# A change to a kernel

A Trainium2 kernel in raw Bass. Each change is traced through the code before it is run; then its result is given, and at the end why.

## The inputs

From the reference program:

~~~python
D_MODEL = 1024
BATCH = 1
SEQ = 256
DEPTH = 1
LRU_W = 256
LRU_BLOCKS = 4
LRU_BLOCK_W = LRU_W // LRU_BLOCKS
LRU_C = 8.0
CONV_W = 4
MLSTM_HEADS = 4
MLSTM_HEAD_DIM = 64
MLSTM_W = MLSTM_HEADS * MLSTM_HEAD_DIM
MLSTM_CHUNK = 64
SB_HEADS = 4
SB_HEAD_DIM = 64
SB_W = SB_HEADS * SB_HEAD_DIM
SB_BLOCK = 128
FF = ((8 * D_MODEL // 3 + 255) // 256) * 256
EPS = 1e-6
SPLIT_SIZES = (LRU_W, LRU_W, 2 * MLSTM_W, MLSTM_W, MLSTM_W, MLSTM_HEADS, MLSTM_HEADS,
               SB_W, SB_W, SB_W, D_MODEL, D_MODEL, D_MODEL)
IN_COLS = sum(SPLIT_SIZES)
MIX_WIDTH = D_MODEL
HEAD_DIM = 64
A_WIDTH = D_MODEL // 4
B_WIDTH = D_MODEL // 2
C_WIDTH = D_MODEL // 4
A_HEADS = A_WIDTH // HEAD_DIM
B_HEADS = B_WIDTH // HEAD_DIM
C_GROUPS = C_WIDTH // HEAD_DIM
IN_COLS_2 = 2 * A_WIDTH + 3 * B_WIDTH + 2 * C_WIDTH
CHUNK = 128
MOBA_BLOCK = 256
MOBA_TOPK = 3
Q_BLK = 64
CONV_WIDTH = 31
MEM_LEN = 256
X_HEADS = 4
X_HEAD_DIM = D_MODEL // X_HEADS
D_FF = 4 * D_MODEL
def setup_inputs(seed=0):
    out = dict(first_inputs(seed))
    for name, value in second_inputs(seed + 1).items():
        if name != "x":
            out[name + "_2"] = value
    return out
def setup_inputs(seed=0):
    import zlib
    import numpy as np
    out = dict(_drawn_inputs(seed))
    spreads = {}
    factors = {'norm_mix_g': 3.277,
     'lru_ba': 8.0,
     'lru_bx': 8.0,
     'mlstm_ig_b': 8.0,
     'norm_ffn_g': 3.388,
     'gate_ln_g_2': 3.015,
     'gate_ln_b_2': 7.552,
     'b_s_2': 5.675,
     'b_dw_2': 2.877,
     'conv_gn_b_2': 5.012}
    for name, (base, spread) in spreads.items():
        noise = np.random.default_rng([zlib.crc32(name.encode()), seed]).standard_normal(out[name].shape)
        drawn = base * np.exp(spread * noise) if base else spread * noise
        out[name] = __import__('jax').numpy.asarray(drawn.astype(out[name].dtype))
    for name, factor in factors.items():
        out[name] = (out[name] * factor).astype(out[name].dtype)
    return out
~~~

## The kernel

This version passes the check below. Parts that the changes do not touch are left out, as marked.

~~~python
from contextlib import ExitStack
import math
import concourse.bass as bass
from concourse import mybir
P = 128
T = 256
TT = T // P
D = 1024
KD = D // P
F1 = 2816
F2 = 4096
NB = 512
# ... lines 13 to 36 left out
def plan_weights(w):
    groups, chunks = [], {}
    def add(key, src, row0, kts, cols, view):
        ids = []
        per = GROUP // view
        for k in range(0, kts, per):
            nk = min(per, kts - k)
            dmas = [(src, row0 + k * P, nk, d, c, n) for d, c, n in cols]
            groups.append((dmas, view, nk, max(d + n for d, _, n in cols)))
            ids.append((len(groups) - 1, list(range(k, k + nk))))
        chunks[key] = ids
    win = w["w_in"]
    for key, cols in (("lru", [(0, 0, 512)]), ("qk", [(0, 512, 512)]), ("ifsv", [(0, 1536, 8), (8, 2056, 256)]),
                      ("vo", [(0, 1024, 512)]), ("sqk", [(0, 1544, 512)])):
        add(key, win, 0, KD, cols, NB)
# ... lines 52 to 55 left out
    for key, row in (("wo_top", 0), ("wo_bottom", 4 * P)):
        for c in range(2):
            add((key, c), w["w_o"], row, 4, [(0, c * NB, NB)], NB)
# ... lines 59 to 64 left out
    def add_kv(c):
        add(("kv", c), w["w_xkv_2"], 0, KD, [(0, c * NB, NB)], NB)
    add_kv(0)
    for key, c in (("zc", 2048), ("q2", 512), ("k2", 1024), ("za", 0), ("v2", 1536)):
        add(key, w["w_in_2"], 0, KD, [(0, c, NB)], NB)
    for c in range(1, 3):
        add_kv(c)
    for key, row in (("mix_top", 0), ("mix_bottom", 4 * P)):
        for c in range(2):
            add((key, c), w["w_out_2"], row, 4, [(0, c * NB, NB)], NB)
# ... lines 75 to 85 left out
    return groups, chunks
class Semaphores:
    def __init__(self, new):
# ... lines 89 to 171 left out
        self.post_sum = new("post_sum")
# ... lines 173 to 201 left out
        self.w_used = new("w_used")
# ... lines 203 to 214 left out
        self.zg = new("zg")
# ... lines 216 to 226 left out
def two_blocks(nc, w, out):
    groups, chunks = plan_weights(w)
    n_groups = len(groups)
    ctx = ExitStack()
    with ctx:
# ... lines 232 to 289 left out
        s_k = carve(2, T)
        s_v = carve(TT, T)
        if_tok = carve(TT, 8)
        cols = carve(2, TT, 4)
        MEM = top[0]
        m_e = carve(4, DIAG)
        m_tmp = carve(TT, T)
        rows = carve(6, T)
        neg_tri_r, neg_one_r = (arena_r[:, top[0] + i * P:top[0] + (i + 1) * P] for i in range(2))
        neg_tri = carve(P)
        neg_one = carve(P)
        carve(4, P)
        gate_w = carve(2, 2, P)
        ones4 = carve(T)
        era = top[0]
        lru_x = carve(2, T + 3)
        lru_g = carve(2, T)
        m_x = carve(4, T + 3)
        m_x_used = m_x[:, :, 0:T].rearrange("p (a b) s -> p a b s", b=2)
        m_qk = gates[:, :, 2 * NB:3 * NB].rearrange("p a (b s) -> p a b s", b=2)
        top1 = top[0]
        top[0] = era
        sb_a = carve(4, DIAG)
        top[0] = max(top[0], top1)
        m_row = nc.dram_tensor("m_row", (4, T), F32, kind="Internal").ap()
        m_rows = y[:, 2:6, :]
        sb_high = [in2(arena_r[:, 6 * T + t * 3 * D + 2 * D:6 * T + t * 3 * D + 2 * D + 2 * DIAG]) for t in range(TT)]
        sb_low = [in2(arena_r[:, MEM + 4 * DIAG + 2 * T + t * 2 * DIAG:MEM + 4 * DIAG + 2 * T + (t + 1) * 2 * DIAG])
                  for t in range(TT)]
        l_r, l_i, l_u, l_a = (gates[:, :, 2 * D + i * T:2 * D + (i + 1) * T] for i in range(4))
        l_s, xa = (gates[:, :, D + NB + i * T:D + NB + (i + 1) * T] for i in range(2))
        mem = arena[:, MEM:MEM + TT * D].rearrange("p (t d) -> p t d", t=TT)
        mem_t = flat(xn[:, :, :]).rearrange("p (k t) -> p k t", k=KD)
        x_t = arena[:, SHARE - TT * 3 * D:SHARE - TT * 3 * D + KD * T].rearrange("p (k t) -> p k t", k=KD)
        share_1 = [arena[:, SHARE + i * NB:SHARE + (i + 1) * NB] for i in range(4)]
        share_2 = [flat(s_v)] + [arena[:, era + i * NB:era + (i + 1) * NB] for i in range(3)]
        top[0] = 0
        h_act = carve(2 * T)
        h_tmp = carve(2 * T)
        h_val = carve(2 * T)
        h_low = [carve(2 * T) for _ in range(2)]
        top[0] = 0
        spatial_t = carve(4, P)
        k_high = rounded(4, T)
        k_mem = carve(4, T)
        v_high = [rounded(TT, NB)]
        v_low = [rounded(TT, NB)]
        attn = top[0]
        sc = carve(8, DIAG)
        pt = carve(4, DIAG)
        q2 = carve(4, T)
        k2 = carve(4, T)
        v2 = carve(TT, NB)
        zg = carve(TT, NB)
        vn = carve(TT, T)
        dist = carve(DIAG)
        glu = carve(2, T + DW_TAPS - 1)
        cv = carve(2, T)
        cx = carve(2 * T)
        cs = carve(2 * T)
        ln_g = carve(T)
        ln_b = carve(T)
        top[0] = attn
        post_junk = carve(TT, D)
        top[0] = attn
        x_p = carve(4, TT, T)
        x_pt_high = rounded(4, TT, T)
        x_pt_low = rounded(4, TT, T)
        v_high.append(rounded(TT, NB))
        v_low.append(rounded(TT, NB))
        x_q = carve(4, T)
        wide = ctx.enter_context(nc.psum_tensor("wide", [P, 4, NB], F32))
        bank = [wide[:, i, :] for i in range(4)]
        bank += [ctx.enter_context(nc.psum_tensor(f"bank{i}", [P, NB], F32)) for i in range(4, 8)]
        sem = Semaphores(lambda name: ctx.enter_context(nc.semaphore(name)))
        FINE = len(chunks["lru"]) + 1
        first_in = [ctx.enter_context(nc.semaphore(f"first_in{k}")) for k in range(4 * FINE)]
        x_t_in = [ctx.enter_context(nc.semaphore(f"x_t_in{i}")) for i in range(2)]
        raw_in = [ctx.enter_context(nc.semaphore(f"raw_in{s}")) for s in range(RAW)]
        def first(tiles, kt):
            return part(tiles, kt // 4)[:, kt % 4, :]
        def arrived(g):
            return 16 * sum(len(groups[i][0]) for i in range(g % RAW, g + 1, RAW) if i >= FINE)
        pool_groups = {g for key in ("q2", "k2", "za", "v2", ("kv", 1), ("kv", 2)) for g, _ in chunks[key]}
        def by_pool(g):
            return g % 2 == 1 and g in pool_groups
        def low_sem(g):
            return sem.low_by_pool if by_pool(g) else sem.low_by_dve
        def before(g):
            return sum(by_pool(i) == by_pool(g) for i in range(g + 1))
        def part(tiles, g):
            _, view, nk, width = groups[g]
            return tiles[g % len(tiles)][:, :].rearrange("p (k n) -> p k n", n=view)[:, 0:nk, 0:width]
        def split_of(kt, is_mem):
            if is_mem:
                return hid_h[kt // 4][:, kt % 4, :], hid_l[kt // 4][:, kt % 4, :]
            k = slice(kt % 2 * T, (kt % 2 + 1) * T)
            return act_hl[:, kt // 2, 0, k], act_hl[:, kt // 2, 1, k]
        def both_of(kt):
            return act_hl[:, kt // 2, :, kt % 2 * T:(kt % 2 + 1) * T]
        def wide_of(b, low_part):
            return wide[:, 2 * b:2 * b + 2, low_part * T:(low_part + 1) * T]
        BRANCH_ORDER = (0, 0), (0, 1), (1, 0), (2, 0), (1, 1), (2, 1)
        def branch_of(b):
            return (hid1_h[b], hid1_l[b]) if b < 2 else (in2(act_hl[:, 2, 0, :]), in2(act_hl[:, 2, 1, :]))
        def hidden_of(c, first_ffn):
            return (hid1_h[c % 2], hid1_l[c % 2]) if first_ffn else (hid_h[c % 2], hid_l[c % 2])
        def col(name, i=0):
            return vec[:, VEC_OFF[name] + i:VEC_OFF[name] + i + 1]
        def f32(ap):
            return ap.bitcast(F32)
        def rep_2():
            return rep[:, :].unsqueeze(1).broadcast_to([P, 2, T])
        TURN_BANK = (4, 5, 6, 7), (5, 6, 7, 4)
        NORM_GAIN = ["norm_mix_g", "norm_ffn_g", "pre_mix_g_2", "mem_g_2", "pre_x_g_2", "pre_ffn_g_2"]
        X_READY_END = 4 + 4 + 2 + 5 * TT
        FINAL, POST = 6, 7
        SQRT_2_PI = math.sqrt(2 / math.pi)
        block = ctx.enter_context(nc.Block())
        class Count:
            def __init__(self):
                self.steps, self.counts, self.used, self.pairs = 0, {}, 0, 0
            def seen(self, name, n=1):
                self.counts[name] = self.counts.get(name, 0) + n
                return self.counts[name]
            def step(self):
                self.steps += 1
                return self.steps
            def pair(self, back=0):
                i = 2 * ((self.pairs - 1 - back) % 2)
                return bank[i], bank[i + 1]
            def groups_of(self, key, mode):
                for g, kts in chunks[key]:
                    yield g, kts
                    self.used += 1
                self.pairs += {"W": 2, "S": 2, "F": 0}.get(mode, 1)
        @block.sync
        def _(sp):
            for g, (dmas, view, nk, width) in enumerate(groups):
                if g == FINE - 1:
                    sp.dma_start(x[:, :, :], w["x"].rearrange("(t p) d -> p t d", p=P)).then_inc(sem.x_in, 16)
                if g == FINE + 1:
                    sp.dma_start(if_bias[:, :], w["if_bias"]).then_inc(sem.bias_in, 16)
                    sp.dma_start(gate_w, w["gate_w"]).then_inc(sem.gate_w, 16)
                if g == chunks[("gate", 1)][0][0]:
                    sp.wait_ge(sem.m_stab, 1)
                    sp.dma_start(m_row, rows[0:4, 4, :]).then_inc(sem.m_row, 16)
                    sp.wait_ge(sem.m_row, 16)
                    sp.dma_start(m_rows, m_row.partition_broadcast(P)).then_inc(sem.m_row, 16)
                if g >= RAW:
                    sp.wait_ge(low_sem(g - RAW), before(g - RAW))
                tile = part(raw, g)
                if g < FINE:
                    (src, row, n, d, c, cw), = dmas
                    for k in range(n):
                        sp.dma_start(tile[:, k, :], src[row + k * P:row + (k + 1) * P, c:c + cw])\
                          .then_inc(first_in[g * n + k], 16)
                        if g < 2 and k % 2 and g * n + k + 1 < KD:
                            k0 = g * n + k + 1
                            sp.dma_start(x_t[:, k0:k0 + 2, :], w["x_t"][:, k0:k0 + 2, :]).then_inc(first_in[k0], 16)
                    continue
                for src, row, n, d, c, cw in dmas:
                    sp.dma_start(tile[:, 0:n, d:d + cw],
                                 src[row:row + n * P, c:c + cw].rearrange("(k p) n -> p k n", p=P))\
                      .then_inc(raw_in[g % RAW], 16)
            for t in range(TT):
                for c in range(2):
                    sp.wait_ge(sem.x_ready, X_READY_END - 2 * TT + 1 + 2 * t + c)
                    sp.dma_start(out[t * P:(t + 1) * P, c * NB:(c + 1) * NB], x[:, t, c * NB:(c + 1) * NB])\
# ... lines 459 to 461 left out
        def _(pool):
            me = Count()
            split = [0]
            def split_low(upto):
                while split[0] < min(upto, n_groups):
# ... lines 467 to 471 left out
                    if g >= SPLIT:
                        pool.wait_ge(sem.w_used, g - SPLIT + 1)
# ... lines 474 to 556 left out
            def post_norm(i):
                for t in range(TT):
                    pool.wait_ge(sem.post_sum, me.seen("post_sum", 3 - 2 * t))
                    rsqrt(POST + i, t, True)
            def ahead_of(key, mode):
                for g, _ in chunks[key]:
                    split_low(g + LEAD + 1)
# ... lines 564 to 574 left out
            ahead_of("q2", "C")
            ahead_of("k2", "C")
            ahead_of("za", "T")
            ln_rstd()
            ahead_of("v2", "T")
            ahead_of(("kv", 1), "C")
            ahead_of(("kv", 2), "T")
# ... lines 582 to 587 left out
        def _(act):
# ... lines 589 to 592 left out
            def split_high(upto):
                while split[0] < min(upto, n_groups):
# ... lines 595 to 599 left out
                    if g >= SPLIT:
                        act.wait_ge(sem.w_used, g - SPLIT + 1)
# ... lines 602 to 646 left out
            def norm_split(n):
                for q in range(4):
                    if n == 1:
                        act.wait_ge(sem.w_used, me.used - 2 if q < 2 else me.used)
                    elif n != 3 and q == 0:
                        act.wait_ge(sem.w_used, me.used - (n in (2, 4)))
# ... lines 653 to 661 left out
            def split_tile(t, quarters=range(4)):
                if t:
                    act.wait_ge(sem.w_used, me.used)
# ... lines 665 to 672 left out
            def hidden_tok():
                for t, b in enumerate(me.pair()):
                    if t:
                        act.wait_ge(sem.w_used, me.used)
# ... lines 677 to 702 left out
            def copy_pair(d0, d1, done, scale=1.0, func=ACT.Copy):
                act.wait_ge(sem.w_used, me.used)
# ... lines 705 to 710 left out
            def gate_in(c):
                if c >= 3:
                    act.wait_ge(sem.y_a, 1)
                act.wait_ge(sem.w_used, me.used)
# ... lines 715 to 717 left out
            def ifsv_in():
                act.wait_ge(sem.w_used, me.used)
# ... lines 720 to 722 left out
            def vo_in():
                act.wait_ge(sem.w_used, me.used)
# ... lines 725 to 792 left out
            def high_of_branch(b):
                act.wait_ge((sem.y_a, sem.y_b, sem.y_c)[b], 1)
                if b == 2:
                    act.wait_ge(sem.w_used, me.used)
                f(flat(branch_of(b)[0]), flat(y[:, 2 * b:2 * b + 2, :]), ACT.Copy).then_inc(sem.act_h, 1)
            def turn_merged(c):
                act.wait_ge(sem.w_used, me.used - (3, 1)[c])
# ... lines 800 to 803 left out
            def hidden_low():
                act.wait_ge(sem.w_used, me.used)
# ... lines 806 to 814 left out
            def hidden2(c):
# ... lines 816 to 821 left out
                act.wait_ge(sem.w_used, me.used)
# ... lines 823 to 827 left out
            def za_in():
                act.wait_ge(sem.w_used, me.used)
# ... lines 830 to 839 left out
            def qk2_in(i):
                d = (q2, k2)[i]
                copy_pair(d[:, 0:2, :], d[:, 2:4, :], sem.qk2_in, (0.125, 1.0)[i])
            def zc_in():
                act.wait_ge(sem.w_used, me.used)
# ... lines 845 to 877 left out
            def post_in(c, tiles=range(TT)):
                for t in tiles:
# ... lines 880 to 882 left out
                    else:
                        act.wait_ge(sem.w_used, me.used)
                    square(b[:, :], t, c, post_junk[:, t, c * NB:(c + 1) * NB], sem.post_sum)
            def post_acc():
                for t in range(TT):
                    act.wait_ge(sem.ffn_scale, t + 1)
                    for c in range(2):
                        if c == 0:
                            act.wait_ge(sem.tile0_used, me.seen("tile0_used"))
                        elif t == 1:
                            act.wait_ge(sem.w_used, me.used)
                        f(post_junk[:, t, c * NB:(c + 1) * NB], bank[4 + 2 * t + c][:, :], ACT.Square,
                          scale=inv[:, TT + t:TT + t + 1], accum_out=sums[:, t, c:c + 1]).then_inc(sem.post_sum, 1)
                    k = 2 * (POST + 2) + t
                    act.wait_ge(sem.post_sum, 8 + 2 * t + 2)
# ... lines 898 to 911 left out
            def x_out(i):
                if i == 0:
                    act.wait_ge(sem.w_used, me.used)
# ... lines 915 to 917 left out
            def ahead_of(key, mode, hold=False):
                for g, _ in me.groups_of(key, mode):
                    if not (hold and g == chunks[key][-1][0]):
                        split_high(g + LEAD + 1)
            def ahead_of_half(key, i):
                split_high(chunks[key][i][0] + LEAD + 1)
                me.used += 1
                me.pairs += i
# ... lines 926 to 934 left out
            ahead_of("lru", "C")
            rep_out()
            vectors()
            ahead_of("qk", "C")
            ahead_of("ifsv", "T")
            ifsv_in()
            ahead_of_half("vo", 0)
            if_rows()
            ahead_of_half("vo", 1)
            vo_in()
            lru_gates()
            ahead_of("sqk", "C")
            mlstm_cols()
            ahead_of_half(("gate", 0), 0)
            mlstm_qk()
            ahead_of_half(("gate", 0), 1)
# ... lines 951 to 968 left out
            ahead_of_half(("gate", 5), 0)
            rep_out(7)
            norm_split(3)
            ahead_of_half(("gate", 5), 1)
# ... lines 973 to 984 left out
            for c in range(n1 + 1):
                if c < n1:
                    ahead_of(("up1", c), "S" if c >= 2 else "C")
# ... lines 988 to 993 left out
            ahead_of_half(("kv", 0), 0)
            norm_stat(2)
            ahead_of_half(("kv", 0), 1)
# ... lines 997 to 999 left out
            ahead_of("zc", "C")
            zc_in()
            ahead_of("q2", "C")
            qk2_in(0)
            ahead_of("k2", "C")
            qk2_in(1)
            ahead_of("za", "T")
            moba_exp(0)
            ahead_of_half("v2", 0)
            za_in()
            ahead_of_half("v2", 1)
            moba_scale(0)
            moba_exp(1)
            copy_pair(v2[:, 0, :], v2[:, 1, :], sem.v2_in)
            ahead_of_half(("kv", 1), 0)
            moba_turned(0)
            ahead_of_half(("kv", 1), 1)
# ... lines 1017 to 1019 left out
            ahead_of(("kv", 2), "T")
# ... lines 1021 to 1033 left out
            ahead_of(("kv", 3), "T")
# ... lines 1035 to 1037 left out
            ahead_of(("xq", 0), "C")
            xq_high()
            ahead_of_half(("xq", 1), 0)
            x_exp(0)
            ahead_of_half(("xq", 1), 1)
# ... lines 1043 to 1046 left out
            ahead_of_half(("xo", 0), 0)
            x_out(1)
            ahead_of_half(("xo", 0), 1)
# ... lines 1050 to 1063 left out
            ahead_of_half(("up2", 1), 0)
            hidden_turned()
            ahead_of_half(("up2", 1), 1)
# ... lines 1067 to 1069 left out
            for c in range(2, n2 + 1):
                if c < n2:
                    ahead_of(("up2", c), "S" if c >= 2 else "C")
# ... lines 1073 to 1077 left out
        def _(dve):
# ... lines 1079 to 1082 left out
            def split_low(upto):
                while split[0] < min(upto, n_groups):
# ... lines 1085 to 1089 left out
                    if g >= SPLIT:
                        dve.wait_ge(sem.w_used, g - SPLIT + 1)
# ... lines 1092 to 1154 left out
            def up_low(j):
                g = chunks[("up2", 0)][1][0]
                if j == 0:
                    dve.wait_ge(sem.w_high, g + 1 - FINE)
                    dve.wait_ge(sem.w_used, g - SPLIT + 1)
# ... lines 1160 to 1177 left out
            def scaled_in(dst, done, scale, scale_1=None):
                dve.wait_ge(sem.w_used, me.used)
# ... lines 1180 to 1302 left out
            def merge(i):
# ... lines 1304 to 1308 left out
                else:
                    dve.wait_ge(sem.w_used, chunks[("branch", b)][0][0] + 1)
# ... lines 1311 to 1331 left out
            def wait_tile(t, split):
                if split and t == 0:
                    dve.wait_ge(sem.tile0_used, me.seen("tile0_used"))
                else:
                    dve.wait_ge(sem.w_used, me.used)
# ... lines 1337 to 1353 left out
            def hidden1(c):
# ... lines 1355 to 1357 left out
                else:
                    dve.wait_ge(sem.w_used, me.used)
# ... lines 1360 to 1420 left out
                dve.wait_ge(sem.mixed, me.seen("mixed"))
                for t in range(TT):
                    for h in range(4):
                        d = slice(h * 64, h * 64 + 64)
                        ins = stt(vn[:, t, d], bank[5][:, t * T + h * 64:t * T + h * 64 + 64], col("b_s_2", h),
                                  zg[:, t, d], ADD, MUL)
                    ins.then_inc(sem.ya2_tok, 1)
            def moba_scores(i):
                if i == 0:
                    dve.wait_ge(sem.dist, me.seen("dist", 2))
                for h in range(4 * i, 4 * i + 4):
                    dve.wait_ge(sem.mo_s, me.seen("mo_s"))
                    stt(sc[:, h, :], dist, 2.0 ** -(h + 1), bank[4 + h % 4][:, 0:DIAG], MUL, ADD)\
                        .then_inc(sem.mo_sc, 1)
                dve.wait_ge(sem.mo_sc, me.seen("mo_sc", 4))
                r = slice(4 * i, 4 * i + 4)
                for t, (a, n) in enumerate(((0, P), (P, 2 * P))):
                    dve.tensor_reduce(neg_max[:, 8 * t + 4 * i:8 * t + 4 * i + 4], sc[:, r, a:a + n], AX.X, MAX,
                                      negate=True).then_inc(sem.mo_max, 1)
            def moba_norm(i):
                dve.wait_ge(sem.mo_p, me.seen("mo_p", 4))
                for t in range(TT):
                    k = 8 * t + 4 * i
                    ins = dve.reciprocal(soft[:, k:k + 4], soft[:, k:k + 4])
                ins.then_inc(sem.mo_r, 1)
            def zc_in():
                dve.memset(glu[:, :, 0:DW_TAPS - 1], 0.0).then_inc(sem.dve_step, 1)
                dve.wait_ge(sem.dve_step, me.step())
                dve.wait_ge(sem.zc_t, me.seen("zc_t"))
                stt(glu[:, :, DW_TAPS - 1:], in2(cs), 1.0, in2(me.pair()[0][:, :]), ADD, MUL).then_inc(sem.zc_in, 1)
                dve.wait_ge(sem.zc_in, me.seen("zc_in"))
            def conv_dw(first, end):
                conv(cv, glu, range(first, end), lambda j, c: dw[:, 2 * j + c:2 * j + c + 1], 2, 0)
            def conv_bias():
                for c in range(2):
                    ts(cv[:, c, :], cv[:, c, :], 0.5, col("b_dw_2", c), MUL, ADD).then_inc(sem.conv_done, 1)
                dve.wait_ge(sem.conv_done, me.seen("conv_done", 2))
            def group_mean():
                dve.wait_ge(sem.gn_mean, me.seen("gn_mean"))
                tt(cx, flat(cv), bank[6][:, :], SUB).then_inc(sem.dve_step, 1)
                dve.wait_ge(sem.dve_step, me.step())
                tt(cs, cx, cx, MUL).then_inc(sem.gn_sq, 1)
            def group_norm():
                dve.wait_ge(sem.gn_sd, me.seen("gn_sd"))
                dve.reciprocal(cs, cs).then_inc(sem.dve_step, 1)
                dve.wait_ge(sem.dve_step, me.step())
                tt(cx, cx, cs, MUL).then_inc(sem.dve_step, 1)
                dve.wait_ge(sem.dve_step, me.step())
                for c in range(2):
                    a = cx[:, c * T:(c + 1) * T]
                    ts(a, a, col("conv_gn_g_2", c), col("conv_gn_b_2", c), MUL, ADD).then_inc(sem.gn_z, 1)
            def group_silu():
                dve.wait_ge(sem.gn_t, me.seen("gn_t"))
                stt(cx, cs, 1.0, cx, ADD, MUL).then_inc(sem.gn_y, 1)
            def group_norm_low():
                dve.wait_ge(sem.act_h, me.seen("act_h"))
                stt(act_hl[:, 3, 1, :], cx, 0.5, f32(act_hl[:, 3, 0, :]), MUL, SUB).then_inc(sem.act_hl, 1)
            def gain(b, t, c):
                dve.wait_ge(sem.post_sum, me.seen("post_sum"))
                if c == 0 and t == 0:
                    dve.wait_ge(sem.row_in, me.seen("row_in", 16))
                cut = slice(c * NB, (c + 1) * NB)
                tt(xn[:, t, cut], b[:, :], row_g[:, cut], MUL).then_inc(sem.zg, 1)
            def add_normed(i, t, halves=(0, 1)):
                if halves[0] == 0:
                    dve.wait_ge(sem.zg, me.seen("zg", 3 - 2 * t))
                    dve.wait_ge(sem.rstd, me.seen("rstd"))
                k = 2 * (POST + i) + t
                for cut in [slice(h * NB, (h + 1) * NB) for h in halves] if i else (slice(0, D),):
                    stt(x[:, t, cut], xn[:, t, cut], rstd[:, k:k + 1], x[:, t, cut], MUL, ADD).then_inc(sem.x_ready, 1)
            def post_first():
                for t, b in enumerate(me.pair()):
                    gain(b, t, 0)
            def post_last(i, then=None):
                for t, b in enumerate(me.pair()):
                    gain(b, t, 1)
                    if t and then:
                        then()
                    add_normed(i, t)
            def post_acc():
                for t in range(TT):
                    k = 2 * (POST + 2) + t
                    for c in range(2):
                        dve.wait_ge(sem.post_sum, me.seen("post_sum"))
                        if c == 0 and t == 0:
                            dve.wait_ge(sem.row_in, me.seen("row_in", 16))
                        cut = slice(c * NB, (c + 1) * NB)
                        stt(xn[:, t, cut], bank[4 + 2 * t + c][:, :], inv[:, t:t + 1], row_g[:, cut], MUL, MUL)\
                            .then_inc(sem.zg, 1)
                        if c == 0:
                            ts(var[:, k:k + 1], sums[:, t, 0:1], EPS, None, ADD).then_inc(sem.left_sum, 1)
                    dve.wait_ge(sem.zg, me.seen("zg", 2))
                    dve.wait_ge(sem.post_sd, t + 1)
                    dve.reciprocal(rstd[:, k:k + 1], rstd[:, k:k + 1]).then_inc(sem.dve_step, 1)
                    dve.wait_ge(sem.dve_step, me.step())
                    for c in range(2):
                        cut = slice(c * NB, (c + 1) * NB)
                        stt(x[:, t, cut], xn[:, t, cut], rstd[:, k:k + 1], x[:, t, cut], MUL, ADD)\
                            .then_inc(sem.x_ready, 1)
            def kv_low(c, pair):
                for i, b in enumerate(pair):
                    dve.wait_ge(sem.kv_in, 2 * c + i + 1)
                    if c == 0:
                        tt(hid1_h[i][:, :, :], in2(b[:, :]), f32(k_high[:, 2 * i:2 * i + 2, :]), SUB).then_inc(sem.x_low, 1)
                    else:
                        tt(v_low[c - 2][:, i, :], b[:, :], f32(v_high[c - 2][:, i, :]), SUB).then_inc(sem.x_low, 1)
            def xq_low():
                for i, b in enumerate(me.pair()):
                    dve.wait_ge(sem.x_high, me.seen("x_high"))
                    k = slice(2 * i, 2 * i + 2)
                    stt(hid_l[0][:, k, :], in2(b[:, :]), 1 / 16, f32(hid_h[0][:, k, :]), MUL, SUB).then_inc(sem.xq_in, 1)
            def xq_plain():
                dve.wait_ge(sem.w_used, me.used)
                for i, b in enumerate(me.pair()):
                    ts(x_q[:, 2 * i:2 * i + 2, :], in2(b[:, :]), 1 / 16, None, MUL).then_inc(sem.xq_in, 1)
            def x_turned(i):
                for h in (2 * i, 2 * i + 1):
                    dve.wait_ge(sem.x_high, me.seen("x_high"))
                    tt(flat(x_pt_low[:, h, :, :]), bank[4 + h][:, :], f32(flat(x_pt_high[:, h, :, :])), SUB)\
                        .then_inc(sem.x_low, 1)
            def x_max(i):
                if i == 0:
                    dve.wait_ge(sem.rstd, me.seen("rstd", TT))
                for h in (2 * i, 2 * i + 1):
                    m = neg_max[:, 2 * h:2 * h + 2]
                    dve.wait_ge(sem.x_s, me.seen("x_s"))
                    dve.tensor_reduce(m, in2(bank[4 + h][:, :]), AX.X, MAX, negate=True).then_inc(sem.dve_step, 1)
                    dve.wait_ge(sem.dve_step, me.step())
                    tt(m, m, rstd[:, 8:8 + TT], MUL).then_inc(sem.x_max, 1)
            def x_norm(i):
                for h in (2 * i, 2 * i + 1):
                    dve.wait_ge(sem.x_p, me.seen("x_p"))
                    dve.reciprocal(soft[:, 2 * h:2 * h + 2], soft[:, 2 * h:2 * h + 2]).then_inc(sem.dve_step, 1)
                    dve.wait_ge(sem.dve_step, me.step())
                    for t in range(TT):
                        ins = ts(x_p[:, h, t, :], x_p[:, h, t, :], soft[:, 2 * h + t:2 * h + t + 1], None, MUL)
                    ins.then_inc(sem.x_n, 1)
            def ahead_of(key, mode, hold=False):
                for g, _ in me.groups_of(key, mode):
                    if not (hold and g == chunks[key][-1][0]):
                        split_low(g + LEAD + 1)
            def ahead_of_half(key, i):
                split_low(chunks[key][i][0] + LEAD + 1)
                me.used += 1
                me.pairs += i
            setup()
            for kt in range(KD):
                first_split(kt)
                first_low(kt)
            for kt in range(KD, 4 * FINE):
                first_low(kt)
            norm_diag(0)
            ahead_of("lru", "C")
            rep_wait()
            scaled_in((lru_x[:, :, 3:], lru_g), sem.lru_in, 1.0)
            ahead_of_half("qk", 0)
            lru_conv()
            ahead_of_half("qk", 1)
            scaled_in((m_x[:, 0:2, 3:], m_x[:, 2:4, 3:]), sem.qk_in, 1.0)
            ahead_of("ifsv", "T")
            ahead_of_half("vo", 0)
            if_rows()
            mlstm_conv(range(0, 1))
            ahead_of_half("vo", 1)
            mlstm_conv(range(1, 4))
            ahead_of_half("sqk", 0)
            mlstm_cols()
            ahead_of_half("sqk", 1)
            scaled_in((s_q, s_k), sem.sqk_in, 0.125, 1.0)
            ahead_of_half(("gate", 0), 0)
            mlstm_qk()
            ahead_of_half(("gate", 0), 1)
            lru_input()
            mlstm_scores()
            ahead_of(("gate", 1), "T")
            lru_scan()
            mlstm_out()
            lru_out()
            ahead_of(("gate", 2), "T")
            sb_scores()
            ahead_of_half(("gate", 3), 0)
            sb_masks()
            sb_halves()
            ahead_of_half(("gate", 3), 1)
            for b in range(2):
                low_of_branch(b)
            ahead_of(("gate", 4), "T")
            norm_diag(3)
            ahead_of_half(("gate", 5), 0)
            scale_mem()
            norm_split(3)
            ahead_of_half(("gate", 5), 1)
            low_of_branch(2)
            merge(0)
            split_low(me.used + LEAD + 1)
            merge(1)
            merge(2)
            split_low(me.used + LEAD + 2)
            merge(3)
            merge(4)
            turn_merged(0)
            merge(5)
            for b in range(3):
                ahead_of(("branch", b), "W", hold=True)
            ahead_of(("wo_top", 0), "T")
            turn_merged(1)
            ahead_of(("wo_top", 1), "T")
            for c in range(2):
                ahead_of(("wo_bottom", c), "T", hold=c == 1)
                add_x(c, (lambda: norm_split(1, (0, 1))) if c == 1 else None)
            split_low(me.used + LEAD)
            norm_split(1, (2, 3))
            norm_diag(1)
            n1 = F1 // 256
            for c in range(n1 + 1):
                if c < n1:
                    ahead_of(("up1", c), "S" if c >= 2 else "C")
                    if c == 0:
                        rep_wait()
                    hidden1(c)
                if c >= 1:
                    ahead_of(("down1", c - 1), "F")
            add_acc()
            final_norm()
            scale_x()
            ahead_of_half(("kv", 0), 0)
            norm_split(2)
            ahead_of_half(("kv", 0), 1)
            kv_low(0, me.pair())
            ahead_of("zc", "C")
            zc_in()
            ahead_of("q2", "C")
            conv_dw(0, 8)
            ahead_of("k2", "C")
            conv_dw(8, 17)
            ahead_of("za", "T")
            moba_scores(0)
            conv_dw(17, 20)
            moba_norm(0)
            ahead_of("v2", "T")
            conv_dw(20, 24)
            za_in()
            moba_scores(1)
            ln_apply()
            conv_dw(24, 28)
            ahead_of(("kv", 1), "C")
            moba_norm(1)
            conv_dw(28, DW_TAPS)
            conv_bias()
            ahead_of(("kv", 2), "T")
            low_of_bank(1, b=bank[4])
            spatial()
            group_mean()
            low_of_bank(0, b=bank[7])
            kv_low(2, me.pair())
            group_norm()
            ahead_of(("mix_top", 0), "T")
            group_silu()
            group_norm_low()
            ahead_of(("mix_top", 1), "T")
            low_of_bank(2, b=bank[5])
            ahead_of(("mix_bottom", 0), "T")
            post_first()
            ahead_of(("mix_bottom", 1), "T")
            post_last(0)
            ahead_of(("kv", 3), "T")
            norm_split(4)
            kv_low(3, me.pair())
            ahead_of(("xq", 0), "C")
            xq_low()
            ahead_of_half(("xq", 1), 0)
            x_max(0)
            x_norm(0)
            me.used += 1
            me.pairs += 1
            xq_plain()
            x_turned(0)
            x_max(1)
            x_norm(1)
            x_out(0)
            x_turned(1)
            split_low(me.used + LEAD)
            ahead_of_half(("xo", 0), 0)
            x_out(1)
            ahead_of_half(("xo", 0), 1)
            post_first()
            split_low(me.used + LEAD + 1)
            me.used += 2
            me.pairs += 1
            gain(me.pair()[0], 0, 1)
            add_normed(1, 0)
            up_low(0)
            split_tile(0, (0, 1))
            up_low(1)
            gain(me.pair()[1], 1, 1)
            split_tile(0, (2, 3))
            add_normed(1, 1, (0,))
            up_low(2)
            up_low(3)
            add_normed(1, 1, (1,))
            split_tile(1, (0, 1))
            split_low(me.used + LEAD + 1)
            split_tile(1, (2, 3))
            dve.wait_ge(sem.rstd, me.seen("rstd", TT))
            ahead_of(("up2", 0), "T")
            hidden_tok()
            ahead_of_half(("up2", 1), 0)
            hidden_turned()
            ahead_of_half(("up2", 1), 1)
            hidden2(1)
            ahead_of(("down2", 0), "F")
            n2 = F2 // NB
            for c in range(2, n2 + 1):
                if c < n2:
                    ahead_of(("up2", c), "S" if c >= 2 else "C")
                    hidden2(c)
                if c >= 1:
                    ahead_of(("down2", c - 1), "F")
            post_acc()
        @block.tensor
        def _(pe):
            me = Count()
            def mm(dst, lhs, rhs, start=True, stop=True, loose=True):
                return pe.matmul(dst, lhs, rhs, start=start, stop=stop, skip_group_check=loose)
            def mm3(dst, lhs_h, lhs_l, rhs_h, rhs_l, start, stop):
                mm(dst, lhs_l, rhs_h, start, False)
                mm(dst, lhs_h, rhs_l, False, False)
                return mm(dst, lhs_h, rhs_h, False, stop)
            def products(key, mode, c=0, width=NB, fresh=False, tile0=False, first=True, last=True, kt0=0, is_mem=False,
                         at=None, back_first=False, mid=None):
                parity = me.pairs % 2
                ids = chunks[key]
                n_kt = sum(len(kts) for _, kts in ids)
                for g, kts in me.groups_of(key, mode):
# ... lines 1755 to 1763 left out
                    if by_tile or mode == "S":
                        order = [(j, kt, t, both) for t in range(TT) for j, kt in tiles]
                    for j, kt, t, ns in order:
# ... lines 1767 to 1770 left out
                        if key == "lru" and kt == 0:
# ... lines 1772 to 1782 left out
                        if key == "lru" and t == 0:
                            pe.wait_ge(sem.start_hl, kt + 1)
                        elif key != "lru" and fresh and t == 0 and kt % 2 == 0:
                            pe.wait_ge(sem.act_hl, me.seen("act_hl"))
                        if mode == "F":
                            in_h, in_l = (half[:, kt, :] for half in hidden_of(c, key[0] == "down1"))
# ... lines 1789 to 1800 left out
                        elif mode == "C":
# ... lines 1802 to 1812 left out
                    ins.then_inc(sem.w_used, 1)
            def last_down(c):
                parts = chunks[("down2", c)]
                for t in range(TT):
                    for ns in ((0, 1),) if t == 0 else ((0,), (1,)):
                        for g, kts in parts:
# ... lines 1819 to 1826 left out
                            if t == 1 and ns == (1,):
                                ins.then_inc(sem.w_used, 1)
                        if t == 0 or ns == (0,):
                            ins.then_inc(sem.tile0_used, 1)
            def branch_products(i, mid=None):
                b, n = BRANCH_ORDER[i]
                g, kts = chunks[("branch", b)][0]
# ... lines 1834 to 1848 left out
                ins.then_inc((sem.half_used, sem.w_used)[n], 1)
# ... lines 1850 to 1866 left out
            def keep_warm(n):
                pe.wait_ge(sem.ones, 1)
                for _ in range(n):
# ... lines 1870 to 1905 left out
            def out_by_token():
                pair = 2 * (me.pairs % 2)
                parts = chunks[("xo", 1)]
                for t in range(TT):
                    tok = slice(t * P, (t + 1) * P)
                    for g, kts in parts:
# ... lines 1912 to 1920 left out
                        if t:
                            ins.then_inc(sem.w_used, 1)
# ... lines 1923 to 1926 left out
            def up_by_token():
                pair = 2 * (me.pairs % 2)
                parts = chunks[("up2", 0)]
                for t in range(TT):
                    tok = slice(t * P, (t + 1) * P)
                    for g, kts in parts:
# ... lines 1933 to 1946 left out
                        if t:
                            ins.then_inc(sem.w_used, 1)
# ... lines 1949 to 2046 left out
            def moba_scores(i):
                if i == 1:
                    pe.wait_ge(sem.mo_sc, me.seen("mo_sc", 4))
                for h0 in (4 * i, 4 * i + 2):
                    both = [(bank[4 + (h0 + k) % 4], slice(64 * k, 64 * k + 64), (h0 + k) // 2) for k in range(2)]
                    for b, q, n in both:
                        mm(b[:, P:DIAG], q2[q, n, P:T], k2[q, n, :])
                    for b, q, n in both:
                        mm(b[:, 0:P], q2[q, n, 0:P], k2[q, n, 0:P], start=False).then_inc(sem.mo_s, 1)
# ... lines 2056 to 2061 left out
            def moba_first():
                pe.wait_ge(sem.qk2_in, 3)
                moba_scores(0)
# ... lines 2065 to 2075 left out
            def moba_values(i, b):
                for h in (0, 2):
                    ins = weighted(b[:, (h // 2) * T:(h // 2 + 1) * T], v2, pt, 4 * i + h, h)
# ... lines 2079 to 2123 left out
            products("lru", "C", fresh=True)
            products("qk", "C", at={2: rep_made})
# ... lines 2126 to 2131 left out
            products("sqk", "C", at={4: mlstm_cols})
# ... lines 2133 to 2163 left out
            for c in range(n1 + 1):
                if c < n1:
# ... lines 2166 to 2169 left out
                    products(("up1", c), "S" if c >= 2 else "C", fresh=c == 0, at={2: turn_bottom} if c == 0 else None)
# ... lines 2171 to 2175 left out
            products(("kv", 0), "C", is_mem=True, at={KD - 1: turn_scaled})
            products("zc", "C", fresh=True)
            pe.wait_ge(sem.x_low, 2)
            products("q2", "C")
            pe.wait_ge(sem.zc_in, 1)
            products("k2", "C")
            pe.wait_ge(sem.qk2_in, 2)
            products("za", "T", at={1: moba_first})
            pe.wait_ge(sem.qk2_in, 4)
            moba_scores(1)
            products("v2", "T")
            pe.wait_ge(sem.za_in, 2)
            products(("kv", 1), "C", is_mem=True, at={4: turn_first})
# ... lines 2189 to 2192 left out
            products(("kv", 2), "T", is_mem=True, at={4: group_mean})
# ... lines 2194 to 2205 left out
            products(("kv", 3), "T", is_mem=True, at={4: lambda: turn_all(10)})
            products(("xq", 0), "C", fresh=True)
            pe.wait_ge(sem.x_low, 6)
            products(("xq", 1), "C", at={4: lambda: x_scores(0)})
# ... lines 2210 to 2216 left out
            products(("up2", 1), "C", at={4: turn_hidden})
# ... lines 2218 to 2220 left out
            for c in range(2, n2 + 1):
                if c < n2:
# ... lines 2223 to 2226 left out
                    products(("up2", c), "S" if c >= 2 else "C", fresh=c == 0)
# ... lines 2228 to 2236 left out
def laid_out(np, inputs):
# ... lines 2238 to 2245 left out
    flat = [one(name).reshape(-1, P) for name, _ in VEC_A] + [one("w_dw_2").reshape(-1, P)]
# ... lines 2247 to 2269 left out
~~~

## The check

Each version is built for the chip and then run in the instruction-level simulator with its race detector on. The run must end, and the outputs must be finite and agree with the reference within bounds. A version can fail by a data race, a semaphore race, a deadlock, NaN or inf, wrong values, a read of memory that it has not written, or a refusal by the build. The simulator fills memory that was never written with NaN and refuses most reads of bytes that still belong to an earlier tile.

## Change 1, to the kernel above

~~~diff
--- before.py
+++ after.py
@@ -1501,7 +1501,11 @@
                 for t in range(TT):
                     k = 2 * (POST + 2) + t
                     for c in range(2):
-                        dve.wait_ge(sem.post_sum, me.seen("post_sum"))
+                        summed = me.seen("post_sum")
+                        if t == 1 and c == 1:
+                            dve.wait_ge(sem.w_used, n_groups)
+                        else:
+                            dve.wait_ge(sem.post_sum, summed)
                         if c == 0 and t == 0:
                             dve.wait_ge(sem.row_in, me.seen("row_in", 16))
                         cut = slice(c * NB, (c + 1) * NB)
~~~

### Trace

1. The diff has one hunk, in `post_acc` of the vector block. For `t == 1 and c == 1` the wait on `sem.post_sum` becomes `dve.wait_ge(sem.w_used, n_groups)`. The count `me.seen("post_sum")` still advances on each trip. The instruction behind the wait reads `bank[4 + 2 * t + c]`, here bank 7, with `inv[:, 1:2]` and `row_g[:, 512:1024]`, and writes `xn[:, 1, 512:1024]`. No buffer, shape or slot changes.

2. Can the new wait be met? `w_used` is raised once per weight group: `ins.then_inc(sem.w_used, 1)` in `products`, and in `last_down` under `if t == 1 and ns == (1,)`, once for each g of `parts`. Other code waits by group index, such as `dve.wait_ge(sem.w_used, g - SPLIT + 1)`, so the count follows the group number and the last group brings it to `n_groups`. The scalar block waits for `me.used` at the same point, after every group has been counted. Some producer lines are left out, but the printed ones give a reachable value, so no hang shows here.

3. Does the wait cover the tensor engine's write of bank 7? The increment sits on the matmuls of the pass t=1, ns=(1,), the last pass over that half. The Trainium skill's PSUM page says that an increment attached to the engine instruction fires on completion. Reaching `n_groups` therefore means that bank 7 is final. Stale or partial sums are excluded, and the value read by the vector engine is right.

4. Who else touches bank 7 at this time? Scalar `post_acc` runs `f(post_junk[...], bank[4 + 2 * t + c][:, :], ACT.Square, ..., accum_out=sums[:, t, c:c + 1]).then_inc(sem.post_sum, 1)`. By trips:
   - t=0,c=0: scalar reads bank 4 after `tile0_used`; the vector engine waits for that square's `post_sum`.
   - t=0,c=1: bank 5, the same pairing.
   - t=1,c=0: bank 6 after the next `tile0_used`; the vector engine waits for the third `post_sum`.
   - t=1,c=1: scalar passes `act.wait_ge(sem.w_used, me.used)` and reads bank 7. The vector engine now passes `w_used >= n_groups` and reads bank 7.

5. Does anything else order those two reads of bank 7? Forward, from scalar to vector: the third `post_sum` proves only the bank 6 square. `dve.wait_ge(sem.zg, ...)` and `dve.wait_ge(sem.post_sd, t + 1)` stand after the bank 7 read. Backward, from vector to scalar: the bank 7 square waits for `ffn_scale` at 2, which precedes its bank 6 square, and for `w_used`. Neither follows the vector's bank 7 read. No edge exists in either direction, and both engines can be released by the same final increment of `w_used`.

6. Do two reads matter? They cannot change data by an address overlap, but the skill's PSUM page records a collision for a ScalarE read with a VectorE read on one bank and quadrant, with colliding readers mostly getting wrong data. Both operands here span all 128 partitions and all 512 columns of bank 7, so every quadrant is shared. This is a bank conflict without a semaphore, which the race class includes.

7. Other data behind the removed wait: `inv[:, 1:2]` and `inv[:, TT + 1:TT + 2]` are scale values. The scalar square of bank 6 ran after `ffn_scale` at 2, and the third `post_sum` carries that to the vector engine. `row_g` was covered by `row_in` at t=0,c=0. Both close.

8. The sums: `sums[:, 1, 1:2]` is written by the bank 7 square. The vector engine reads only `sums[:, t, 0:1]`, under `if c == 0`, after its `post_sum`. The scalar side waits `act.wait_ge(sem.post_sum, 8 + 2 * t + 2)`, which is 12 for t=1, before the root, and the vector engine takes `rstd` after `post_sd` at 2. The normalisation value remains ordered.

9. Semaphore use: `post_sum` loses one waiter, and no later vector wait on it is printed. `w_used` is only raised, by the tensor engine, and a wait for its final total needs every increment, so ambiguous increments are not a concern.

10. Weighing: the arithmetic, the count and the tail ordering hold. The one fault is bank 7, read by scalar and vector with nothing between them. The remaining doubt is whether the detector treats read against read as a conflict; if it does not, the version would produce right values. The forecast is a PSUM bank conflict reported in the final `post_acc`.

Verdict before the run: it fails with a data race (chance of passing: 17 in 100).

### Result

The version failed with a data race.

~~~text
PsumBankConflict: PSUM bank conflict (core 0): Activation READ(bank7) and the earlier DVE READ(bank7) both use PSUM bank 7, partitions 0-31, and nothing orders them: the earlier instruction is DVE instruction #605 and engine Activation is only synchronized with DVE instructions through #598.
Prior Instruction I-2693 : DVE TensorScalarPtr wait:S[w_used]>=124 out=[dt.float32@xn_set+1536:[[2048, 128], [1, 512]]] in=[dt.float32@bank7_set:[[512, 128], [1, 512]], dt.float32@inv_set+1:[[4, 128], [1, 1]], dt.float32@row_g_set+512:[[1024, 128], [1, 512]]] op0=AluOpType.mult reverse0=False op1=AluOpType.mult reverse1=False apply_transpose=False is_tensor_scalar_addr=False is_scalar_tensor_tensor=True is_tensor_tensor_scan=False negate_second_output=False  update:S[zg]++1
Current Instruction I-1426 : ACT Activation wait:S[w_used]>=124 out=[dt.float32@arena_set+6144:[[17466, 128], [1, 512]], dt.float32@sums_set+3:[[4, 128], [1, 1]]] in=[dt.float32@bank7_set:[[512, 128], [1, 512]], 0, dt.float32@inv_set+3:[[4, 128], [1, 1]], 0] func=ActivationFunctionType.Square  update:S[post_sum]++1
~~~

## Trying a fix

Step 5 found it: neither engine's bank 7 read waits for the other. The DVE multiply (#605, I-2693) and the Activation square (I-1426) both wait only for `w_used` at 124; Activation knows DVE through #598. The square must follow the multiply, which keeps the new DVE wait.

~~~diff
--- before.py
+++ after.py
@@ -366,4 +366,5 @@
         first_in = [ctx.enter_context(nc.semaphore(f"first_in{k}")) for k in range(4 * FINE)]
         x_t_in = [ctx.enter_context(nc.semaphore(f"x_t_in{i}")) for i in range(2)]
+        last_read = ctx.enter_context(nc.semaphore("last_read"))
         raw_in = [ctx.enter_context(nc.semaphore(f"raw_in{s}")) for s in range(RAW)]
         def first(tiles, kt):
@@ -892,4 +893,5 @@
                         elif t == 1:
                             act.wait_ge(sem.w_used, me.used)
+                            act.wait_ge(last_read, 1)
                         f(post_junk[:, t, c * NB:(c + 1) * NB], bank[4 + 2 * t + c][:, :], ACT.Square,
                           scale=inv[:, TT + t:TT + t + 1], accum_out=sums[:, t, c:c + 1]).then_inc(sem.post_sum, 1)
@@ -1511,8 +1513,10 @@
                         cut = slice(c * NB, (c + 1) * NB)
                         stt(xn[:, t, cut], bank[4 + 2 * t + c][:, :], inv[:, t:t + 1], row_g[:, cut], MUL, MUL)\
-                            .then_inc(sem.zg, 1)
+                            .then_inc(last_read if t == 1 and c == 1 else sem.zg, 1)
                         if c == 0:
                             ts(var[:, k:k + 1], sums[:, t, 0:1], EPS, None, ADD).then_inc(sem.left_sum, 1)
-                    dve.wait_ge(sem.zg, me.seen("zg", 2))
+                    dve.wait_ge(sem.zg, me.seen("zg", 2 - t))
+                    if t == 1:
+                        dve.wait_ge(last_read, 1)
                     dve.wait_ge(sem.post_sd, t + 1)
                     dve.reciprocal(rstd[:, k:k + 1], rstd[:, k:k + 1]).then_inc(sem.dve_step, 1)
~~~

The multiply raises `last_read` on completion, and the square waits for it, so the bank 7 reads are ordered. The multiply needs only the bank 6 square and `w_used`, so no cycle arises. Its increment leaves `zg`, whose last wait drops by one; `last_read` guards the final `xn` product. One more semaphore could meet the limit, and a left-out reader of `zg` could miss the increment; both look unlikely. Chance of passing: 90 in 100.

The patched version passed the check.

The pass confirms that the added order closes the race and that the extra semaphore fits; the patched version was not run on a chip. The patch cures the fault and keeps the `w_used` wait, at the price of the square starting after the multiply. "The square must follow the multiply" is a choice: either order closes the race. "The multiply needs only the bank 6 square and `w_used`" omits `row_in`, `zg` and `post_sd` before it.

## Why change 1 failed

The deciding rule is in the Trainium skill's PSUM page: two different engines on one bank and 32-partition quadrant need ordering, reads against reads included. Before the change, the square's `.then_inc(sem.post_sum, 1)` and the vector wait for it supplied that order. The page measured ScalarE and VectorE reads colliding on trn2, with an error status and wrong data. A chip would be exposed whenever the two reads overlap.

The trace in hindsight. The forecast was right, by the real cause. Steps 4 to 6 decided it, and they hold. Recounted: t=1, c=1 gives bank 4+2+1=7, and `8 + 2 * t + 2` is 12 for t=1. The result settles the doubt in step 10, since the detector does object to a read against a read. Step 2 leaned partly on left-out producer lines. Step 7 leaned on left-out lines too, for who writes `inv` and what `ffn_scale` covers. The patched version passes with the `w_used` wait still in place, which bears out that this wait covers the matmuls and lacked only an order against the other reader.

To carry over. When a wait on another reader's completion is replaced by a wait on the PSUM producer, check whether the old wait also kept the two reading engines off the same bank and quadrant; final data does not make simultaneous reads safe.
